# A change to a kernel

A Trainium2 kernel in Tile. Each change is traced through the code before it is run; then its result is given, and at the end why.

## The inputs

From the reference program:

~~~python
D_MODEL = 1024
BATCH = 1
SEQ = 2048
DEPTH = 1
DEC_BATCH = 8
DEC_SEQ = 4
PAST_LEN = 2048
PAGE_SIZE = 128
MIX_W = D_MODEL
M_WIDTH = MIX_W // 2
M_HEADS = 4
M_DV = M_WIDTH // M_HEADS
M_DK = M_DV // 2
QK_W = 2 * M_HEADS * M_DK
CONV_W = 4
CHUNK = 128
A_WIDTH = MIX_W - M_WIDTH
A_HEADS = 8
A_HD = A_WIDTH // A_HEADS
A_KV = 2
A_GROUP = A_HEADS // A_KV
KV_W = A_KV * A_HD
WINDOW = 128
D_FF = 4 * D_MODEL
P_DIM = 256
PROJ_W = QK_W + 2 * M_WIDTH + 2 * M_HEADS + A_WIDTH + 2 * KV_W
EPS = 1e-6
kernel_name = "hymba_mlstm_swa_sink_decode_step"
F32 = jnp.float32
_drawn_inputs = setup_inputs
def setup_inputs(seed: int = 0) -> dict:
    key = jax.random.key(seed)
    ks = jax.random.split(key, 26)
    def nrm(k, shape, s):
        return jax.random.normal(k, shape, F32) * s
    def gain(k, width):
        return 1.0 + 0.1 * jax.random.normal(k, (DEPTH, width), F32)
    b_i = nrm(ks[0], (DEPTH, M_HEADS), 0.1)
    b_f = 3.0 + nrm(ks[1], (DEPTH, M_HEADS), 0.5)
    return {
        'x_prompt': nrm(ks[2], (BATCH, SEQ, D_MODEL), 1.0),
        'x_sample': nrm(ks[3], (DEC_BATCH, DEC_SEQ, D_MODEL), 1.0),
        'p_prompt': nrm(ks[4], (DEPTH, BATCH, SEQ, P_DIM), 1.0),
        'p_sample': nrm(ks[5], (DEPTH, DEC_BATCH, DEC_SEQ, P_DIM), 1.0),
        'state_mlstm_c': nrm(ks[6], (DEPTH, DEC_BATCH, M_HEADS, M_DK, M_DV), 0.5),
        'state_mlstm_n': nrm(ks[7], (DEPTH, DEC_BATCH, M_HEADS, M_DK), 1.0),
        'state_mlstm_m': nrm(ks[8], (DEPTH, DEC_BATCH, M_HEADS), 1.0),
        'state_mlstm_conv': nrm(ks[9], (DEPTH, DEC_BATCH, CONV_W - 1, QK_W), 1.0),
        'cache_swa_k': nrm(ks[10], (DEPTH, DEC_BATCH, WINDOW, A_KV, A_HD), 1.0),
        'cache_swa_v': nrm(ks[11], (DEPTH, DEC_BATCH, WINDOW, A_KV, A_HD), 1.0),
        'norm_mix_pre': gain(ks[12], D_MODEL),
        'w_in': nrm(ks[13], (DEPTH, D_MODEL, PROJ_W), D_MODEL ** -0.5),
        'b_gates': jnp.concatenate([b_i, b_f], axis=-1),
        'conv_w': nrm(ks[14], (DEPTH, CONV_W, QK_W), CONV_W ** -0.5),
        'mlstm_norm': gain(ks[15], M_WIDTH),
        'attn_sinks': nrm(ks[16], (DEPTH, A_HEADS), 1.0),
        'attn_norm': gain(ks[17], A_WIDTH),
        'w_out': nrm(ks[18], (DEPTH, MIX_W, D_MODEL), MIX_W ** -0.5),
        'norm_mix_post': gain(ks[19], D_MODEL),
        'norm_ffn_pre': gain(ks[20], D_MODEL),
        'w_up': nrm(ks[21], (DEPTH, D_MODEL, D_FF), D_MODEL ** -0.5),
        'w_down': nrm(ks[22], (DEPTH, D_FF, D_MODEL), D_FF ** -0.5),
        'norm_ffn_post': gain(ks[23], D_MODEL),
        'w_pgate': nrm(ks[24], (DEPTH, D_MODEL, D_MODEL), D_MODEL ** -0.5),
        'w_pproj': nrm(ks[25], (DEPTH, P_DIM, D_MODEL), P_DIM ** -0.5),
    }
def setup_inputs(seed=0):
    import zlib
    import numpy as np
    out = dict(_drawn_inputs(seed))
    spreads = {}
    factors = {}
    for name, (base, spread) in spreads.items():
        noise = np.random.default_rng([zlib.crc32(name.encode()), seed]).standard_normal(out[name].shape)
        drawn = base * np.exp(spread * noise) if base else spread * noise
        out[name] = __import__('jax').numpy.asarray(drawn.astype(out[name].dtype))
    for name, factor in factors.items():
        out[name] = (out[name] * factor).astype(out[name].dtype)
    return out
~~~

## The kernel

This version passes the check below. Parts that the changes do not touch are left out, as marked.

~~~python
from contextlib import ExitStack
import numpy as np
import concourse.bass as bass
import concourse.tile as tile
from concourse import mybir
from concourse._compat import with_exitstack
F32 = mybir.dt.float32
F32R = mybir.dt.float32r
BF16 = mybir.dt.bfloat16
AF = mybir.ActivationFunctionType
ALU = mybir.AluOpType
PSUM = bass.MemoryType.PSUM
DRAM = bass.MemoryType.DRAM
P = 128
D = 1024
SEQ = 2048
NB = SEQ // P
KT = D // P
DB = 8
DT = 4
NS = DB * DT
MH = 4
MK = 64
MV = 128
AH = 8
AD = 64
WIN = 128
FF = 4096
PD = 256
EPS = 1e-6
BIG = 1e30
O_QK, O_V, O_O, O_G, O_QA, O_KA, O_VA = 0, 512, 1024, 1536, 1544, 2056, 2184
CHUNKS = ((0, 1, 2), (3, 4, 5), (6, 7, 8), (9, 10, 11), (12, 13), (14, 15))
GROUPS = (
# ... lines 35 to 38 left out
CMAX = 3
HS = NS // 2
UW = CMAX * P
WT = 528
FS = 2
QB = 5
SPACE = 6.0
MPACE = 3.0
GBUF = 2
UENG = "d", "d", "ppp", "ppp", "", "p", "pp"
FAST = 4, 2, 2
TSP = 1.4
WBUF = 5
WIDE = 4
DECW = 20.0
DECF = 1.0
UPW = 7.0, 7.0
UPS = 2.8, 3.5
XTW = 2.5, 2.5
XTS = 2.8, 2.8
LBUF = 3
MIXW = 6.0
LODVE = 2
STEPS = FF // (FS * P)
LOOK = 0
LOOKR = 0
def shape_constants():
# ... lines 66 to 82 left out
    kp = np.concatenate([np.tile(np.arange(WIN), DB), WIN + np.tile(np.arange(DT), DB)])
# ... lines 84 to 106 left out
    return np.ascontiguousarray(a, np.float32), np.ascontiguousarray(b, np.float32)
def bc(ap, axis, n):
    v = ap.unsqueeze(axis)
    shape = list(v.shape)
    shape[axis] = n
    return v.broadcast_to(tuple(shape))
class Flow:
    def __init__(self, tc):
        self.tc, self.pe, self.t, self.sides = tc, tc.nc.tensor, 0.0, []
    def issue(self, ins, out, x, passes):
        self.tc.keep_in_program_order(ins)
        n = 1
        for d in list(out.shape)[1:]:
            n *= d
        us = max(0.107, passes * n / 2400.0)
        self.t += us / 2 if out.shape[0] == 64 and passes == 4 else us
    def matmul(self, out, lhsT, rhs, start, stop):
        ins = self.pe.matmul(out, lhsT, rhs, start=start, stop=stop)
        self.issue(ins, out, rhs, 1 if rhs.dtype == F32R else 4)
    def transpose(self, out, src, ident):
        self.issue(self.pe.transpose(out, src, ident), out, src, 2)
    def side(self):
        s = Side()
        self.sides.append(s)
        return s
    def step(self, s):
        while s.gens:
            try:
                s.ready = self.t + next(s.gens[0])
                return
            except StopIteration:
                s.gens.pop(0)
    def tick(self):
        for s in self.sides:
            if s.gens and s.ready <= self.t:
                self.step(s)
    def wait(self, us):
        end = self.t + us
        while self.t < end:
            r = [s.ready for s in self.sides if s.gens]
            t = min(r + [end])
            if t >= end:
                self.t = end
                return
            self.t = max(self.t, t)
            self.tick()
    def drain(self, s):
        while s.gens:
            if s.ready > self.t:
                self.wait(s.ready - self.t)
            self.step(s)
class Side:
    def __init__(self):
        self.gens, self.ready = [], 0.0
    def add(self, gen):
        self.gens.append(gen)
@with_exitstack
def hybrid_layer(ctx: ExitStack, tc: tile.TileContext, A, O):
# ... lines 165 to 181 left out
    const = ctx.enter_context(tc.tile_pool(name="const", bufs=1))
    dram = ctx.enter_context(tc.tile_pool(name="dram", bufs=1, space=DRAM))
    ps_mm = ctx.enter_context(tc.tile_pool(name="ps_mm", bufs=3, space=PSUM))
    ps_s = ctx.enter_context(tc.tile_pool(name="ps_s", bufs=2, space=PSUM))
    ps_m = ctx.enter_context(tc.tile_pool(name="ps_m", bufs=2, space=PSUM))
    ps_o = ctx.enter_context(tc.tile_pool(name="ps_o", bufs=1, space=PSUM))
    def psum(pool_, nm):
        return pool_.tile([P, 512], F32, tag="ps", name=nm)
    def split(hi, lo, src):
        act.copy(hi, src)
        dve.tensor_tensor(lo, src, hi.bitcast(F32), ALU.subtract)
    def split_gain(hi, lo, src, g):
        n = src.shape[2]
        t = jp.tile([P, 4, P], F32, tag="g", name="g" + tname(), bufs=GBUF)[: src.shape[0], : src.shape[1], :n]
        dve.tensor_tensor(t, src, bc(g, 2, n), ALU.mult)
        act.copy(hi, t)
        dve.tensor_tensor(lo, t, hi.bitcast(F32), ALU.subtract)
# ... lines 199 to 201 left out
    def weng():
        nonlocal turns
        turns += 1
        return dve if turns % LODVE == 0 else pool
    def wsplit(hi, lo, src, eng=None):
        act.copy(hi, src)
        (eng or weng()).tensor_tensor(lo, src, hi.bitcast(F32), ALU.subtract)
    class Ring:
        def __init__(self, es, nm, raws, pairs):
            self.nm = nm
            self.raw = es.enter_context(tc.tile_pool(name=nm + "raw", bufs=raws))
            self.pair = es.enter_context(tc.tile_pool(name=nm + "pair", bufs=pairs))
            self.n = 0
            self.plan, self.ready = None, []
        def product(self, i, src):
            if i == 0:
                self.n += 1
                self.blocks = []
                for e in range(2):
                    t = self.wide.tile([P, KT // 2, 2 * P], F32, tag="w", name=f"{self.nm}b{self.n}{e}")
# ... lines 222 to 236 left out
        def block(self, src, eng):
            self.n += 1
            v = []
            for t in "hl":
                t = self.pair.tile([P, WT], F32R, tag=t, name=f"{self.nm}{t}{self.n}")
                v.append(t[:, :512].rearrange("p (k n) -> p k n", k=4))
            wsplit(*v, src, eng)
            return v
        def take(self, n=1):
            while len(self.ready) < n + (LOOK if n > 2 else LOOKR):
                make = next(self.plan, None)
                if make is None:
                    break
                self.ready.append(make())
            out, self.ready = self.ready[:n], self.ready[n:]
            return out
        def tiles(self):
            self.n += 1
            r = self.raw.tile([P, WT], F32, tag="r", name=f"{self.nm}r{self.n}")
            h = self.pair.tile([P, WT], F32R, tag="h", name=f"{self.nm}h{self.n}")
            l = self.pair.tile([P, WT], F32R, tag="l", name=f"{self.nm}l{self.n}")
            return r, h, l
        def row(self, src, n):
            r, h, l = self.tiles()
            dma(r[:, :n], src)
            wsplit(h[:, :n], l[:, :n], r[:, :n])
            return h, l
        def heads(self, src, j, n):
            r, h, l = self.tiles()
            for s in range(2):
                o = s * 256 + j * AD
                dma(r[s * AD : (s + 1) * AD, :n], src[o : o + AD])
            wsplit(h[:, :n], l[:, :n], r[:, :n])
            return h, l
        def multi(self, srcs, kn, n):
            r, h, l = self.tiles()
            v = [t[:, : kn * n].rearrange("p (k n) -> p k n", k=kn) for t in (r, h, l)]
            for off, w, s in srcs:
                dma(v[0][:, :, off : off + w], s)
            wsplit(h[:, : kn * n], l[:, : kn * n], r[:, : kn * n])
            return v[1], v[2]
        def pairs(self, segs):
            r, h, l = self.tiles()
            v = r[:, :512].rearrange("p (k n) -> p k n", k=2)
            for off, src in segs:
                dma(v[:, :, off : off + 128], src)
            rv = r[:, :512].rearrange("p (k s j c) -> p k s j c", k=2, s=2, j=2)
            hv, lv = (t[:, :512].rearrange("p (k j s c) -> p k j s c", k=2, s=2, j=2) for t in (h, l))
            for s in range(2):
                wsplit(hv[:, :, :, s], lv[:, :, :, s], rv[:, :, s])
            return [t[:, :512].rearrange("p (k n) -> p k n", k=2) for t in (h, l)]
    small = ctx.enter_context(tc.tile_pool(name="small", bufs=6))
    ring = Ring(ctx, "w", 5, 7)
    def rows2(k, o, n):
        return w_in[k * P : (k + 2) * P, o : o + n].rearrange("(k p) n -> p k n", p=P)
# ... lines 292 to 337 left out
    tpA = ctx.enter_context(tc.tile_pool(name="tpA", bufs=1))
    jp = ctx.enter_context(tc.tile_pool(name="jp", bufs=1))
    es_proj = ExitStack()
    xpool = es_proj.enter_context(tc.tile_pool(name="xpool", bufs=3))
    xq = {}
    def load_x(src, n, nm):
        x = xpool.tile([P, D], F32, tag="x", name=nm)
        dma(x[:n], src)
        return x
    xq[0] = load_x(xp[0:P, :], P, "x0")
    nca = A["const_a"].shape[1]
    ident = const.tile([P, P], F32, name="ident")
    dma(ident, A["const_a"][:, 0:P])
    nhalf = const.tile([P, 1], F32, name="nhalf")
    pool.memset(nhalf, -0.5)
    ones = const.tile([P, 1], F32, name="ones")
    pool.memset(ones, 1.0)
    rsa = const.tile([P, NB], F32, name="rsa")
    rq = const.tile([P, NB + 1, 2], F32, name="rq")
    prow = const.tile([32, P], F32, name="prow")
    pcol = const.tile([P, 32], F32, name="pcol")
# ... lines 359 to 361 left out
    bi = const.tile([MH, 2], F32, name="bi")
    sink = const.tile([P, AH], F32, name="sink")
# ... lines 364 to 377 left out
    def row_rstd(x, n, dim, tag, nm):
        t = small.tile([P, 3], F32, tag="rs" + tag, name=nm + "t")
        junk = jp.tile([P, D], BF16, tag="j", name=nm + "j", bufs=2)
        act.activation(junk[:n, :dim], x, AF.Square, accum_out=t[:n, 0:1])
        dve.tensor_scalar(t[:n, 1:2], t[:n, 0:1], 1.0 / dim, EPS, ALU.mult, ALU.add)
        pool.tensor_tensor(t[:n, 2:3], t[:n, 1:2], nhalf[:n], ALU.pow)
        return t[:, 2:3]
    class Chunk:
        def __init__(self, pool_, nm):
            self.h, self.l = (
                [pool_.tile([P, KT // 2, UW], F32R, tag=f"{t}{e}", name=f"{nm}{t}{e}") for e in range(2)]
                for t in "hl"
            )
        def at(self, k, c):
            return self.h[k // 4][:, k % 4, c], self.l[k // 4][:, k % 4, c]
        def part(self, e, c):
            return self.h[e][:, :, c], self.l[e][:, :, c]
    def transpose_split(src, hi, lo, pool_, nm, g=None):
        n = src.shape[1] // P
        v = psum(pool_, nm + "t")[:, : n * P].rearrange("p (k t) -> p k t", k=n)
        for i in range(n):
            pe.transpose(v[:, i], src[:, i * P : (i + 1) * P], ident)
        if g is None:
            split(hi, lo, v)
        else:
            split_gain(hi, lo, v, g)
    def transpose_split_s(src, st, nk, pool_, nm, g=None):
        pt = psum(pool_, nm + "t")
        v = pt[:, : nk * NS].rearrange("p (k t) -> p k t", k=nk)
        for i in range(nk):
            pe.transpose(v[:, i], src[:NS, i * P : (i + 1) * P], ident[:NS, :NS])
        parts = st[:, :nk, 0:NS], st[:, :nk, NS : 2 * NS]
        if g is None:
            split(*parts, v)
        else:
            split_gain(*parts, v, g)
    def mm3(ps, a, b, start, stop):
        pe.matmul(ps, a[0], b[0], start=start, stop=False)
        pe.matmul(ps, a[0], b[1], start=False, stop=False)
        pe.matmul(ps, a[1], b[0], start=False, stop=stop)
    def mm2s(ps, st, w, start, stop):
        pe.matmul(ps[:64], st, w[0], start=start, stop=False)
        pe.matmul(ps[:64], st, w[1], start=False, stop=stop)
    def join2(dst, src, tmp):
        act.copy(tmp, src[NS : 2 * NS])
        dve.tensor_tensor(dst, src[:NS], tmp, ALU.add)
    yd = [[dram.tile([P, 512], F32, name=f"yd{b}{e}") for e in range(2)] for b in range(NB)]
    yds = [dram.tile([NS, 512], F32, name=f"yds{e}") for e in range(2)]
    x1d = [dram.tile([P, D], F32, name=f"x1d{b}") for b in range(NB)]
    x1ds = dram.tile([NS, D], F32, name="x1ds")
    es1 = ExitStack()
    keep = es1.enter_context(tc.tile_pool(name="keep", bufs=1, side="right"))
    cst = keep.tile([P, nca - P], F32, name="cst")
# ... lines 431 to 433 left out
    gpre = keep.tile([P, D], F32, name="gpre")
    dma(gpre, A["norm_mix_pre"][0:1, :].broadcast_to((P, D)))
    zsd = dram.tile([NS, 2312], F32, name="zsd")
    Z_V, Z_O, Z_QK, Z_QA, Z_G, Z_KA, Z_VA = 0, 512, 1024, 1536, 2048, 2056, 2184
    hist0 = keep.tile([P, 4, 3], F32, name="hist0")
    pool.memset(hist0, 0.0)
    zero = keep.tile([MH, P], F32, name="zero")
    pool.memset(zero, 0.0)
    pm = es1.enter_context(tc.tile_pool(name="pm", bufs=1, side="right"))
    sm = es1.enter_context(tc.tile_pool(name="sm", bufs=2, side="right"))
    es0 = ExitStack()
    pw = es0.enter_context(tc.tile_pool(name="pw", bufs=1, side="right"))
    sw = es0.enter_context(tc.tile_pool(name="sw", bufs=2, side="right"))
    cv_pool = es_proj.enter_context(tc.tile_pool(name="cv", bufs=2))
    def norm_x(x, n, nm):
        r = row_rstd(x[:n], n, D, "x", nm)
        dve.scalar_tensor_tensor(x[:n], x[:n], r[:n], gpre[:n], ALU.mult, ALU.mult)
    stS = None
    def sample_evac(ps, n, zoff, nm):
        t = cv_pool.tile([NS, 512], F32, tag="se", name=nm + "se", bufs=1)
        join2(t[:, :n], ps[:, :n], t[:, :n])
        dma(zsd[:, zoff : zoff + n], t[:, :n])
    C = None
# ... lines 457 to 459 left out
    def fetch(ci):
        for b in CHUNKS[ci]:
            if b > 0:
                xq[b] = load_x(xp[b * P : (b + 1) * P, :], P, f"x{b}")
                norm_x(xq[b], P, f"x{b}")
        if ci == len(CHUNKS) - 1:
            xq["s"] = load_x(xs, NS, "xs")
            norm_x(xq["s"], NS, "xs")
    chunk = None
    def transpose_x(x, blocks, i, e, pool_):
        hs = slice(e * 512, e * 512 + 512)
        c = slice(i * P, (i + 1) * P)
        transpose_split(xq[blocks[i]][:, hs], *x.part(e, c), pool_, f"x{blocks[i]}{e}")
    def project(ci, blocks):
        nonlocal hist, stS, chunk
        nb = len(blocks)
        W = nb * P
# ... lines 477 to 480 left out
        def samp(w, n, zoff, nm):
            ps = psum(ps_mm, "sp" + nm)
            for k in range(KT):
                mm2s(ps[:, :n], stS[:, k], w(k), k == 0, k == KT - 1)
            sample_evac(ps, n, zoff, nm)
            pe.tick()
        def by2(ts):
            return lambda k: (ts[k // 2][0][:, k % 2], ts[k // 2][1][:, k % 2])
# ... lines 489 to 491 left out
        Kh = pw.tile([P, 2, (CMAX + 1) * P], F32R, tag="Kh", name=f"Kh{ci}", bufs=2)
        Kl = pw.tile([P, 2, (CMAX + 1) * P], F32R, tag="Kl", name=f"Kl{ci}", bufs=2)
# ... lines 494 to 499 left out
        def window_keys(i):
            b = blocks[i]
            kd = pw.tile([P, 2, 2, AD], F32, tag="kd", name=f"kd{b}", bufs=2)
            dve.tensor_copy(kd, bc(r["gv"][i][:, 8:136].rearrange("p (s c) -> p s c", s=2), 2, 2))
            pk = psum(ps_m, f"pk{b}")
            pk3 = pk[:, : 2 * P].rearrange("p (s t) -> p s t", s=2)
            for s in range(2):
                pe.transpose(pk3[:, s], kd[:, s].rearrange("p e c -> p (e c)"), ident)
            split(Kh[:, :, cols(i + 1)], Kl[:, :, cols(i + 1)], pk3)
        def gates_values(i):
            b = blocks[i]
            ps = psum(ps_mm, f"gv{b}")
            for k in range(KT):
                mm3(ps[:, :264], x.at(k, cols(i)), wg(k), k == 0, k == KT - 1)
                pe.tick()
            gv = pw.tile([P, 264], F32, tag="gv", name=f"gvs{b}", bufs=2 * CMAX + 1)
            act.copy(gv, ps[:, :264])
            r["gv"].append(gv)
            pe.tick()
# ... lines 519 to 529 left out
        if sample:
            stS = keep.tile([P, KT, 2 * NS], F32R, name="stS")
# ... lines 532 to 540 left out
        for half in range(2):
            wa = by2(ring.take(4))
            for m in (2 * half, 2 * half + 1):
# ... lines 544 to 551 left out
                t = pw.tile([P, 2, CMAX * P], F32R, tag="qa", name=f"qas{ci}{m}", bufs=QB)
# ... lines 553 to 569 left out
        nh = pm.tile([P, 4, 3], F32, tag="hist", name=f"hist{ci}", bufs=2)
        r["qk"] = []
        for half in range(2):
            wq = by2(ring.take(4))
            for m in (2 * half, 2 * half + 1):
# ... lines 575 to 580 left out
                u = cv_pool.tile([P, 3 + CMAX * P], F32, tag="u", name=f"u{ci}{m}")
# ... lines 582 to 584 left out
                acc = cv_pool.tile([P, CMAX * P], F32, tag="acc", name=f"acc{ci}{m}")
# ... lines 586 to 588 left out
                th = cv_pool.tile([P, CMAX * P], F32, tag="th", name=f"th{ci}{m}", bufs=1)
# ... lines 590 to 594 left out
                t = pm.tile([P, CMAX * P], F32, tag="qk", name=f"qks{ci}{m}", bufs=QB)
# ... lines 596 to 600 left out
        for nm, zoff in (("v", Z_V), ("o", Z_O)):
# ... lines 602 to 623 left out
            for i, b in enumerate(blocks):
                ps = pss[i]
                if nm == "v":
                    t = pm.tile([P, MH, 130], F32, tag="v", name=f"vs{b}", bufs=CMAX)
# ... lines 628 to 630 left out
                else:
                    t = pm.tile([P, 512], F32, tag="o", name=f"os{b}", bufs=CMAX)
# ... lines 633 to 640 left out
    def gate_logs(fx, t1):
        act.activation(t1, fx, AF.Abs)
        act.activation(t1, t1, AF.Exp, scale=-1.0)
        act.activation(t1, t1, AF.Ln, bias=1.0)
        dve.scalar_tensor_tensor(fx, fx, 0.0, t1, ALU.min, ALU.subtract)
    def gates(ci, blocks, r):
        nb = len(blocks)
        W = nb * P
        R = pm.tile([MH, 4, CMAX * P], F32, tag="R", name=f"R{ci}")
# ... lines 650 to 658 left out
    def gate_scans(ci, blocks, r):
        nonlocal mprev
        nb = len(blocks)
        W = nb * P
        R = r["R"]
        lf, bt = R[:, 1], R[:, 3]
        Mt = pm.tile([MH, CMAX * P], F32, tag="Mt", name=f"Mt{ci}")
        mp = pm.tile([MH, CMAX + 1], F32, tag="mp", name=f"mp{ci}", bufs=2)
# ... lines 667 to 685 left out
        mbd = dram.tile([MH, CMAX * P], F32, tag="mbd", name=f"mbd{ci}", bufs=2)
        act.dma_start(mbd[:, :W], Mt[:, :W])
        r["mbd"] = mbd
    def gate_columns(ci, blocks, r):
        nb = len(blocks)
        W = nb * P
        R = r["R"]
        b3 = lambda ap: ap.rearrange("p (n t) -> p n t", t=P)
        pc = psum(ps_m, f"pc{ci}")
        pv = pc[:, : nb * 16].rearrange("p (n q) -> p n q", q=16)
        for i in range(nb):
            for q in range(4):
                pe.transpose(pv[:, i, q * 4 : q * 4 + 4], R[:, q, i * P : (i + 1) * P], ident[:MH, :MH])
        for pr in range(2):
            pe.matmul(
                pc[:, 64 + 4 * pr : 64 + 4 * pr + nb],
                selp[:MH, pr, :],
                b3(R[:, 1, :W])[:, :, P - 1],
                start=True,
                stop=True,
            )
        col = pm.tile([P, 72], F32, tag="col", name=f"col{ci}", bufs=2)
        dve.tensor_copy(col[:, : nb * 16], pc[:, : nb * 16])
        dve.tensor_copy(
            col[:, 64:72].rearrange("p (r n) -> p r n", r=2)[:, :, :nb],
            pc[:, 64:72].rearrange("p (r n) -> p r n", r=2)[:, :, :nb],
        )
        r["col"] = col
    def mlstm_finish(num, e_col, sig, y, n, nm):
        t = small.tile([P, 24], F32, tag="fin", name=nm + "f", bufs=2)
        den = num[:n, :, 128]
        dve.scalar_tensor_tensor(t[:n, 0:4], den, -1.0, den, ALU.mult, ALU.max)
        dve.scalar_tensor_tensor(t[:n, 4:8], e_col, 8.0, t[:n, 0:4], ALU.mult, ALU.max)
        dve.reciprocal(t[:n, 8:12], t[:n, 4:8])
        junk = jp.tile([P, MV], BF16, tag="jm", name=nm + "jm")
        for h in range(MH):
            act.activation(junk[:n], num[:n, h, 0:MV], AF.Square, scale=t[:n, 8 + h : 9 + h], accum_out=t[:n, 12 + h : 13 + h])
        dve.tensor_scalar(t[:n, 16:20], t[:n, 12:16], 1.0 / MV, EPS, ALU.mult, ALU.add)
        pool.tensor_tensor(t[:n, 20:24], t[:n, 16:20], nhalf[:n].broadcast_to((n, 4)), ALU.pow)
        dve.tensor_tensor(t[:n, 20:24], t[:n, 20:24], t[:n, 8:12], ALU.mult)
        for h in range(MH):
            c = slice(h * MV, (h + 1) * MV)
            dve.scalar_tensor_tensor(y[:n, c], num[:n, h, 0:MV], t[:n, 20 + h : 21 + h], sig[:n, c], ALU.mult, ALU.mult)
    def mlstm_chunk(r, blocks):
        nonlocal C
        qk, col = r["qk"], r["col"]
        rows = lambda h: slice((h % 2) * MK, (h % 2) * MK + MK)
        cq = lambda i, q, h: col[:, i * 16 + q * 4 + h : i * 16 + q * 4 + h + 1]
        Ws = {}
        def weights(i):
            Wt = sm.tile([P, MH, P], F32, tag="Wt", name=f"Wt{blocks[i]}")
            dma(Wt, bc(r["mbd"][:, i * P : (i + 1) * P], 0, P))
            dve.tensor_tensor(Wt, Wt, bc(mask, 1, MH), ALU.add)
            for h in range(MH):
                act.activation(Wt[:, h], Wt[:, h], AF.Exp, bias=cq(i, 0, h), scale=-1.0)
            Ws[i] = Wt
        todo = []
        def finish():
            if todo and len(r.get("o", ())) == len(blocks):
                i, num = todo.pop(0)
                y = sm.tile([P, 512], F32, tag="ym", name=f"ym{blocks[i]}")
                mlstm_finish(num, col[:, i * 16 + 8 : i * 16 + 12], r["o"][i], y, P, f"m{blocks[i]}")
                dma(yd[blocks[i]][0], y)
        weights(0)
        yield 3.0
        for i, b in enumerate(blocks):
            c = slice(i * P, (i + 1) * P)
            v = r["v"][i]
            if i + 1 < len(blocks):
                weights(i + 1)
            pK = psum(ps_m, f"mK{b}")
            for p in range(2):
                pe.transpose(pK[:, p * P : (p + 1) * P], qk[2 + p][:, c], ident)
            kw = sm.tile([P, MH, MK], F32, tag="kw", name=f"kw{b}")
            dve.tensor_tensor(
                kw, pK[:, 0:256].rearrange("p (h d) -> p h d", h=MH), bc(col[:, i * 16 + 12 : i * 16 + 16], 2, MK), ALU.mult
            )
            yield MPACE
            pS = [psum(ps_m, f"mS{b}{e}")[:, : 2 * P].rearrange("p (h t) -> p h t", h=2) for e in range(2)]
            for h in range(MH):
                pe.matmul(pS[h % 2][:, h // 2], qk[2 + h // 2][rows(h), c], qk[h // 2][rows(h), c], start=True, stop=True)
            Wt = Ws.pop(i)
            We = Wt.rearrange("p (g e) t -> p e g t", e=2)
            for e in range(2):
                dve.tensor_tensor(We[:, e], pS[e], We[:, e], ALU.mult)
            while len(todo) > 1:
                finish()
                yield 0.5
            num = sm.tile([P, MH, 130], F32, tag="num", name=f"num{b}")
            yield MPACE
            if C is not None:
                pX = [psum(ps_m, f"mX{b}{p}").rearrange("p (h t) -> p h t", h=2) for p in range(2)]
                for h in range(MH):
                    pe.matmul(pX[h % 2][:, h // 2, :130], qk[h // 2][rows(h), c], C[rows(h), h // 2], start=True, stop=True)
                for h in range(MH):
                    dve.tensor_scalar(num[:, h], pX[h % 2][:, h // 2, :130], cq(i, 1, h), None, ALU.mult)
                yield MPACE
            pI = [psum(ps_m, f"mI{b}{p}").rearrange("p (h t) -> p h t", h=2) for p in range(2)]
            for h in range(MH):
                pe.matmul(pI[h // 2][:, h % 2, :130], Wt[:, h], v[:, h], start=True, stop=True)
            for p in range(2):
                n_ = num[:, 2 * p : 2 * p + 2]
                if C is None:
                    act.copy(n_, pI[p][:, :, :130])
                else:
                    dve.tensor_tensor(n_, pI[p][:, :, :130], n_, ALU.add)
            yield MPACE
            pU = psum(ps_m, f"mU{b}").rearrange("p (h t) -> p h t", h=2)
            for h in range(MH):
                pe.matmul(pU[rows(h), h // 2, :130], kw[:, h], v[:, h], start=True, stop=True)
            Cn = sm.tile([P, 2, 130], F32, tag="C", name=f"C{b}")
            for p in range(2):
                if C is None:
                    dve.tensor_copy(Cn[:, p], pU[:, p, :130])
                else:
                    dve.scalar_tensor_tensor(
                        Cn[:, p], C[:, p], col[:, 64 + 4 * p + i : 65 + 4 * p + i], pU[:, p, :130], ALU.mult, ALU.add
                    )
            C = Cn
            todo.append((i, num))
            finish()
            yield MPACE
        while todo:
            finish()
            yield 0.5
    def swa_chunk(r, blocks):
        units = [(i, j) for i in range(len(blocks)) for j in range(4)]
        sinks = sink.rearrange("p (s j) -> p s j", s=2)
        S, T, pos, ts = {}, {}, {}, {}
        start = lambda i: P if blocks[i] == 0 else 0
        def scores(i, j):
            b, lo = blocks[i], start(i)
            if j == 0:
                ts[i] = sw.tile([P, 32], F32, tag="swt", name=f"swt{b}")
            t = ts[i]
            pS = psum(ps_s, f"aS{b}{j}").rearrange("p (s k) -> p s k", s=2)
            ks = slice(i * P + lo, i * P + 2 * P)
            for s in range(2):
                q = r["qa"][j][:, s, i * P : (i + 1) * P]
                pe.matmul(pS[:, s, lo:], q, r["Kh"][:, s, ks], start=True, stop=False)
                pe.matmul(pS[:, s, lo:], q, r["Kl"][:, s, ks], start=False, stop=True)
            s_ = sw.tile([P, 2, 2 * P + 2], F32, tag="s", name=f"s{b}{j}", bufs=3)
            pool.tensor_copy(s_[:, :, 2 * P : 2 * P + 1], sinks[:, :, j : j + 1])
            mx, nm, sm, rd = (t[:, q * 8 + 2 * j : q * 8 + 2 * j + 2] for q in range(4))
            for s in range(2):
                h = 4 * s + j
                dve.tensor_tensor_reduce(
                    s_[:, s, lo : 2 * P], pS[:, s, lo:], bias[:, j, lo:], 1.0 if s == 0 else 0.0625, sink[:, h : h + 1], ALU.add, ALU.max, mx[:, s : s + 1]
                )
            dve.tensor_scalar(nm, mx, -1.0, None, ALU.mult)
            for s in range(2):
                e_ = s_[:, s, lo : 2 * P + 1]
                act.activation(e_, e_, AF.Exp, bias=nm[:, s : s + 1], accum_out=sm[:, s : s + 1])
            dve.reciprocal(rd, sm)
            for s in range(2):
                e_ = s_[:, s, lo : 2 * P]
                dve.tensor_scalar(e_, e_, rd[:, s : s + 1], None, ALU.mult)
            S[i, j] = s_
        def turn(i, j):
            b, k0 = blocks[i], start(i) // P
            s_ = S.pop((i, j))
            pT = psum(ps_s, f"aT{b}{j}").rearrange("p (s k q) -> p s k q", s=2, k=2)
            pt = sw.tile([P, 2, 2, P], F32, tag="pt", name=f"pt{b}{j}")
            for s in range(2):
                for k in range(k0, 2):
                    pe.transpose(pT[:, s, k], s_[:, s, k * P : (k + 1) * P], ident)
            act.copy(pt[:, :, k0:], pT[:, :, k0:])
            T[i, j] = pt
        def values(i, j):
            b, k0 = blocks[i], start(i) // P
            if j == 0:
                pos[i] = psum(ps_o, f"aO{b}").rearrange("p (j q) -> p j q", j=4)
            pO, pt = pos[i], T.pop((i, j))
            for k in range(k0, 2):
                vw = r["gv"][i] if k else prev["va"]
                for s in range(2):
                    vs = slice(136 + s * AD, 136 + (s + 1) * AD)
                    pe.matmul(pO[s * AD : (s + 1) * AD, j], vw[:, vs], pt[:, s, k], start=k == k0, stop=k == 1)
            if j < 3:
                return
            prev["va"] = r["gv"][i]
            y = sw.tile([P, 512], F32, tag="ya", name=f"ya{b}")
            act.copy(y.rearrange("p (j q) -> p j q", j=4), pO)
            dma(yd[b][1], y)
            sq = sw.tile([P, 512], F32, tag="ya", name=f"sq{b}")
            act.activation(sq.rearrange("p (j q) -> p j q", j=4), pO, AF.Square)
            ss = sw.tile([P, P], F32, tag="ss", name=f"ss{b}", bufs=1)
            dve.tensor_reduce(ss, sq.rearrange("p (j q) -> p q j", j=4), mybir.AxisListType.X, ALU.add)
            sums.append((i, ss))
        def rstd(i, ss):
            b, t = blocks[i], ts[i]
            pR = psum(ps_m, f"aR{b}")
            pe.matmul(pR[:, 0:1], ss, ones, start=True, stop=True)
            dve.tensor_scalar(t[:, 0:1], pR[:, 0:1], 1.0 / 512, EPS, ALU.mult, ALU.add)
            pool.tensor_tensor(rsa[:, b : b + 1], t[:, 0:1], nhalf, ALU.pow)
        sums = []
        for n in range(len(units) + 3):
            while sums:
                rstd(*sums.pop())
            if 2 <= n < len(units) + 2:
                values(*units[n - 2])
            if 1 <= n < len(units) + 1:
                turn(*units[n - 1])
            if n < len(units):
                scores(*units[n])
            yield SPACE
    NCB = 808
    def decode_mlstm(sp):
        cb = sp.tile([P, NCB], F32, name="cb")
# ... lines 895 to 900 left out
        zqk = sp.tile([NS, 512], F32, name="zqk")
        dma(zqk, zsd[:, Z_QK : Z_QK + 512])
        zg = sp.tile([NS, 2 * MH], F32, name="zg")
# ... lines 904 to 911 left out
        hrow = sp.tile([DB * 3, 512], F32, name="hrow")
# ... lines 913 to 918 left out
        u = sp.tile([P, 4, DB, 7], F32, name="su")
        dve.tensor_copy(u[:, :, :, 0:3], ph[:, 0:96].rearrange("p (m b j) -> p m b j", m=4, b=DB))
        dve.tensor_copy(u[:, :, :, 3:7], ph[:, 128:256].rearrange("p (m b j) -> p m b j", m=4, b=DB))
        acc = sp.tile([P, 4, DB, DT], F32, name="sacc")
# ... lines 923 to 926 left out
        th = sp.tile([P, 4, DB, DT], F32, name="sth")
        act.activation(th, acc, AF.Tanh)
        qk = sp.tile([P, 4, NS], F32, name="sqk")
        qk4 = qk.rearrange("p m (b t) -> p m b t", b=DB)
        dve.scalar_tensor_tensor(qk4, th, 1.0, acc, ALU.add, ALU.mult)
        pg = psum(ps_s, "dpg")
# ... lines 933 to 935 left out
        mps = sp.tile([MH, DB], F32, name="mps")
        dma(mps, A["state_mlstm_m"].rearrange("l b h -> h (l b)"))
        lf = sp.tile([MH, 2, NS], F32, name="slf")
# ... lines 939 to 944 left out
        R = sp.tile([MH, 5, NS], F32, name="sR")
# ... lines 946 to 949 left out
        mnew = sp.tile([MH, 2, DB], F32, name="mnew")
        dve.tensor_tensor(mnew[:, 0], v3(bt)[:, :, DT - 1], v3(Mt)[:, :, DT - 1], ALU.add)
        dma(O[10].rearrange("l b h -> h (l b)"), mnew[:, 0])
        dve.tensor_tensor(v3(R[:, 1]), bc(mps, 2, DT), v3(Mt), ALU.subtract)
        dve.scalar_tensor_tensor(R[:, 2], bt, -1.0, Mt, ALU.mult, ALU.subtract)
        dve.tensor_tensor(v3(R[:, 3]), v3(R[:, 0]), v3(Mt)[:, :, DT - 1 : DT].broadcast_to((MH, DB, DT)), ALU.subtract)
# ... lines 956 to 963 left out
        col = sp.tile([NS, 16], F32, name="scol")
        dve.tensor_copy(col, pc[:NS, 0:16])
        dec8 = sp.tile([DB, MH], F32, name="dec8")
# ... lines 967 to 971 left out
        dec = sp.tile([P, 16], F32, name="sdec")
# ... lines 973 to 977 left out
        Wt = sp.tile([NS, MH, NS], F32, name="sW")
# ... lines 979 to 981 left out
        rows = lambda h: slice((h % 2) * MK, (h % 2) * MK + MK)
        pS = [psum(ps_s, f"dpS{e}")[:NS, : 2 * NS].rearrange("p (h t) -> p h t", h=2) for e in range(2)]
        for h in range(MH):
            pe.matmul(pS[h % 2][:, h // 2], qk[rows(h), 2 + h // 2], qk[rows(h), h // 2], start=True, stop=True)
        We = Wt.rearrange("p (g e) t -> p e g t", e=2)
# ... lines 987 to 989 left out
        va = sp.tile([NS, MH, 130], F32, name="sva")
# ... lines 991 to 993 left out
        num = sp.tile([NS, MH, 130], F32, name="snum")
# ... lines 995 to 1003 left out
        q2 = sp.tile([NS, MH, 2, MK], F32, name="sq2")
        for e in range(2):
            dve.tensor_copy(q2[:, :, e], pq[:NS, 0:256].rearrange("p (h d) -> p h d", h=MH))
        kw = sp.tile([NS, MH, MK], F32, name="skw")
# ... lines 1008 to 1012 left out
        qm = sp.tile([P, MH, 4, NS], F32, name="sqm")
        for h in range(MH):
            dve.tensor_tensor(qm[:, h], bc(pq2[:, h * NS : (h + 1) * NS], 1, 4), qmask, ALU.mult)
        cs = sp.tile([P, 4, MH, 130], F32, name="scs")
# ... lines 1017 to 1037 left out
        so = sp.tile([NS, 512], F32, name="sso")
# ... lines 1039 to 1041 left out
        y = sp.tile([NS, 512], F32, name="sym")
        mlstm_finish(num, col[:, 8:12], so, y, NS, "dm")
        dma(yds[0], y)
        for h in range(MH):
            km = sp.tile([NS, DB, MK], F32, tag="skm", name=f"skm{h}", bufs=1)
# ... lines 1047 to 1067 left out
    def decode_swa(sp):
        nk = DB * WIN + NS
        bias_s = sp.tile([P, nk], F32, name="bias_s")
        dma(bias_s, A["const_b"][:, NCB : NCB + nk])
        zqa = sp.tile([NS, 512], F32, name="zqa")
        dma(zqa, zsd[:, Z_QA : Z_QA + 512])
        zkv = sp.tile([NS, 256], F32, name="zkv")
        dma(zkv, zsd[:, Z_KA : Z_KA + 256])
        y = sp.tile([NS, 512], F32, name="sya")
        kc = sp.tile([WIN, DB, 128], F32, name="skc")
        vc = sp.tile([WIN, DB, 128], F32, name="svc")
        dma(kc, A["cache_swa_k"].rearrange("l b s k d -> s (l b) (k d)"))
        dma(vc, A["cache_swa_v"].rearrange("l b s k d -> s (l b) (k d)"))
        snk = sp.tile([P, 2], F32, name="ssnk")
# ... lines 1082 to 1090 left out
        qt = sp.tile([AD, 2, P], F32, name="sqt")
# ... lines 1092 to 1094 left out
        for kv in range(2):
            kts = sp.tile([AD, nk], F32, tag="skts", name=f"skts{kv}", bufs=1)
# ... lines 1097 to 1106 left out
            s_ = sp.tile([P, nk], F32, tag="sss", name=f"sss{kv}", bufs=1)
            t = sp.tile([P, 8], F32, tag="sst", name=f"sst{kv}", bufs=2)
# ... lines 1109 to 1128 left out
            pts = sp.tile([P, 9, P], F32, tag="spts", name=f"spts{kv}", bufs=1)
# ... lines 1130 to 1151 left out
    def decode():
        yield DECW
        for dec in (decode_mlstm, decode_swa):
            with tc.tile_pool(name=dec.__name__, bufs=1, side="right", reuse_waits="tile") as sp:
                for us in dec(sp):
                    yield DECF * us
    for ci, blocks in enumerate(CHUNKS):
# ... lines 1159 to 1165 left out
    tpB = es2.enter_context(tc.tile_pool(name="tpB", bufs=1, reuse_waits="tile"))
    fpA = es2.enter_context(tc.tile_pool(name="fpA", bufs=3, reuse_waits="tile"))
    fpB = es2.enter_context(tc.tile_pool(name="fpB", bufs=3, reuse_waits="tile"))
    gp = es2.enter_context(tc.tile_pool(name="gp", bufs=1, reuse_waits="tile"))
    es_lp = ExitStack()
    lp = es_lp.enter_context(tc.tile_pool(name="lp", bufs=LBUF, reuse_waits="tile"))
    def open_lp():
        nonlocal es_lp, lp
        es_lp = ExitStack()
        lp = es_lp.enter_context(tc.tile_pool(name="lp", bufs=LBUF, side="right", reuse_waits="tile"))
    def gain(src, nm):
        g = gp.tile([P, D], F32, tag="g", name=nm)
        dma(g, src[0:1, :].broadcast_to((P, D)))
        return g
    gpost, gffn = gain(A["norm_mix_post"], "gpost0"), None
    def load(src, n, nm):
        t = lp.tile([P, D], F32, tag="ld", name=nm)
        dma(t[:n], src)
        return t
    ms = {}
    def finished(b, half, g, scale):
        n, nm = tok(b)
        if half == 0:
            ms[b] = small.tile([P, 6], F32, tag="ms", name=f"ms{nm}", bufs=8)
        v = f[b][:n, half * 512 : half * 512 + 512]
        junk = jp.tile([P, D], BF16, tag="j", name=f"j{nm}{half}", bufs=2)
        act.activation(junk[:n, :512], v, AF.Square, scale=scale, accum_out=ms[b][:n, half : half + 1])
        eng = (pool, dve)[half]
        eng.tensor_tensor(v, v, g[:n, half * 512 : half * 512 + 512], ALU.mult)
    def residual(b, rs, x):
        n, nm = tok(b)
        for half in range(2):
            hs = slice(half * 512, half * 512 + 512)
            dve.scalar_tensor_tensor(f[b][:n, hs], f[b][:n, hs], rs, x[:n, hs], ALU.mult, ALU.add)
    def rstd(b):
        n, nm = tok(b)
        t = ms[b]
        dve.tensor_scalar(t[:n, 2:3], t[:n, 0:1], t[:n, 1:2], EPS, ALU.add, ALU.add)
        pool.tensor_tensor(t[:n, 3:4], t[:n, 2:3], nhalf[:n], ALU.pow)
        return t[:n, 3:4]
    def tok(b):
        return (NS, "s") if b == "s" else (P, f"{b}")
# ... lines 1208 to 1210 left out
    def chunk_tile(ci, nm):
        return Chunk(tpA if ci == 0 else tpB, nm)
    def join_s(dst, ps, w, nm):
        t = lp.tile([P, D], F32, tag="ld", name=nm + "j")
        join2(dst, ps[:, :w], t[:NS, :w])
    def post_mix(b, src, x1dst):
        n, nm = tok(b)
        i = NB if b == "s" else b
        x = load(src, n, f"xr{nm}")
        residual(b, rstd(b), x)
        dma(x1dst, f[b][:n])
        junk = jp.tile([P, D], BF16, tag="j", name=f"ju{nm}", bufs=2)
        t = ms[b]
        act.activation(junk[:n], f[b][:n], AF.Square, scale=1.0 / 32, accum_out=t[:n, 4:5])
        dve.tensor_scalar(t[:n, 5:6], t[:n, 4:5], EPS, None, ALU.add)
        dve.reciprocal(rq[:n, i, 0:1], t[:n, 5:6])
        dve.tensor_scalar(rq[:n, i, 1:2], rq[:n, i, 0:1], 1.0 / 32, None, ALU.mult)
    def mix_load(gi, ci, c, sample):
        x = yt[ci] = chunk_tile(ci, f"yt{gi}{ci}")
        sample = sample and ci == 0
        if sample:
            yt["s"] = sp2.tile([P, KT, 2 * NS], F32R, tag="s", name="sy2")
        todo = [(i, b, lp.tile([P, D], F32, tag="ld", name=f"y_{b}"), yd[b]) for i, b in enumerate(c)]
        if sample:
            todo.append((None, "s", lp.tile([P, D], F32, tag="ld", name="y_s"), yds))
# ... lines 1236 to 1248 left out
    def mix_mm(gi, ci, c, sample):
        x = yt[ci]
        sample = sample and ci == 0
        for b in c:
            f[b] = (fpA if ci == 0 else fpB).tile([P, D], F32, tag="f", name=f"f{b}")
        if sample:
            f["s"] = fpA.tile([P, D], F32, tag="f", name="fs")
# ... lines 1256 to 1312 left out
    cvo = sm.tile([3, 512], F32, tag="ym", name="cvo")
# ... lines 1314 to 1318 left out
    hp = es2.enter_context(tc.tile_pool(name="hp", bufs=5, reuse_waits="tile"))
    wp = es2.enter_context(tc.tile_pool(name="wp", bufs=WBUF, reuse_waits="tile"))
    sp2 = es2.enter_context(tc.tile_pool(name="sp2", bufs=2, reuse_waits="tile"))
# ... lines 1322 to 1324 left out
    def mlp(gi, chunks, sample):
        nonlocal gffn
        gffn = gain(A["norm_ffn_post"], f"gffn{gi}")
        G = f"{gi}"
        if sample:
            f["t"] = es2.enter_context(tc.tile_pool(name="ft", bufs=1, reuse_waits="tile")).tile(
                [P, KT, len(chunks[1]) * P + NS], F32, name="ft"
            )
        def up(s, ci, wu, hid):
            c = chunks[ci]
            W = len(c) * P + (HS if sample else 0)
            x = ut[ci]
            for ft in range(FS):
# ... lines 1338 to 1344 left out
                t = wp.tile([P, UW], F32, tag="re", name="re" + nm)[:, :W]
                hidden(s, ci, ft, t, ps[:, :W], hid)
                pe.tick()
        def hidden(s, ci, ft, t, src, hid):
            nm, W = f"{G}{s}{ci}{ft}", t.shape[1]
            act.activation(t, src, AF.Relu)
            act.square(t, t)
            hid[ci, ft] = [hp.tile([P, UW], F32R, tag=f"h{e}", name=f"h{e}{nm}") for e in "hl"]
            split(*(y[:, :W] for y in hid[ci, ft]), t)
            if sample and ci == 1:
                for y, z in zip(hid[0, ft], hid[1, ft]):
                    pool.tensor_copy(z[:, W : W + HS], y[:, W - HS : W].bitcast(F32))
        def temp(nm, n):
            return ring.wide.tile([P, KT // 2, 2 * P], F32, tag="w", name=f"{nm}{G}")[:, :, :n]
        def sums():
            nonlocal X
            W = len(chunks[0]) * P + (HS if sample else 0)
            B = [[[y[:, :, :W] for y in ut[ci].part(e, slice(0, W))] for e in range(2)] for ci in range(2)]
            T = [[tp.tile([P, KT // 2, W], F32R, name=f"t{i}{e}{G}") for e in "hl"] for i in range(3)]
# ... lines 1364 to 1388 left out
            X = [*B[0], T[1], B[1][0], T[2], T[0], B[1][1]]
        def last_sum():
            n = X[3][0].shape[2] // 2
            for q in range(2):
                c = slice(q * n, (q + 1) * n)
                b12, b22 = [[y[:, :, c].bitcast(F32) for y in X[i]] for i in (3, 6)]
                h, l = [y[:, :, c] for y in X[3]]
                t, t3 = [temp(f"tl{i}{q}", n) for i in range(2)]
                dve.tensor_tensor(t, b22[0], b12[0], ALU.subtract)
                dve.tensor_tensor(t3, b22[1], b12[1], ALU.subtract)
                dve.tensor_tensor(t3, t3, t, ALU.add)
                act.copy(h, t3)
                dve.tensor_tensor(l, t3, h.bitcast(F32), ALU.subtract)
        def up_both(s, X, hid):
            W = X[0][0].shape[2]
            nm = f"{G}{s}"
            turn = iter(X)
            def product(n):
                ps = psum(ps_s, f"up{nm}{n}")[:, :W]
                w, x = ring.take()[0], next(turn)
                for k in range(4):
                    mm3(ps, [t[:, k] for t in w], [t[:, k] for t in x], k == 0, k == 3)
                    pe.tick()
                return ps
            t = [wp.tile([P, UW], F32, tag="re", name=f"re{nm}{n}")[:, :W] for n in range(4)]
# ... lines 1414 to 1429 left out
            def mm(i, ft):
                if ft == 0:
                    ps[i] = psum(ps_mm, f"dn{G}{s}{names[i]}")[:, : out(i).shape[1]]
                mm3(ps[i], w(i, ft), x(i, ft), ft == 0, ft == FS - 1)
                pe.tick()
# ... lines 1435 to 1446 left out
        def down(s, ci, half, wd, hid):
            c = chunks[ci]
            if sample and ci == 1:
                W = len(c) * P + NS
# ... lines 1451 to 1463 left out
        def down_weights():
            return [[t[:, :512] for t in w] for w in ring.take(FS)]
        X = None
        for s in range(STEPS):
# ... lines 1468 to 1480 left out
            if s == FAST[gi] - 1:
# ... lines 1482 to 1484 left out
                tp = es_t.enter_context(tc.tile_pool(name="tp", bufs=1, side="right", reuse_waits="tile"))
                ring.wide = es_t.enter_context(tc.tile_pool(name="wide", bufs=WIDE, side="right", reuse_waits="tile"))
# ... lines 1487 to 1504 left out
    def post_ffn(b, x1src):
        n, nm = tok(b)
        i = NB if b == "s" else b
        x = load(x1src, n, f"x1_{nm}")
        rs = rstd(b)
        dve.tensor_tensor(rs, rs, rq[:n, i, 0:1], ALU.mult)
        residual(b, rs, x)
    def finish(b, half, pg, pv, n, nm):
        hs = slice(half * 512, half * 512 + 512)
        t = gw.tile([P, 512], F32, tag="sg", name=f"sg{nm}{half}")
        act.activation(t[:n], pg, AF.Tanh, scale=0.5)
        dve.scalar_tensor_tensor(t[:n], t[:n], 1.0, pv, ALU.add, ALU.mult)
        o = gw.tile([P, 512], F32, tag="ot", name=f"ot{nm}{half}")
        dve.scalar_tensor_tensor(o[:n], t[:n], 0.5, f[b][:n, hs], ALU.mult, ALU.add)
        dst = y_s[:, hs] if b == "s" else y_p[b * P : (b + 1) * P, hs]
        dma(dst, o[:n])
    def gate_post(gi, ci, c, sample):
# ... lines 1522 to 1544 left out
        if sample:
            xt["s"] = sp2.tile([P, KT, 2 * NS], F32R, tag="s", name="sx2")
            transpose_split_s(f["s"], xt["s"], KT, ps_m, "xts")
    def gate_embed(gi, ci, c, sample):
        ph = gw.tile([P, 2, CMAX * P], F32R, tag="ph", name=f"ph{gi}{ci}")
        pl = gw.tile([P, 2, CMAX * P], F32R, tag="pl", name=f"pl{gi}{ci}")
        xt["p", ci] = (ph, pl)
        sample = sample and ci == 1
        for i, b in enumerate(c):
            t = gw.tile([P, PD], F32, tag="p", name=f"p{b}")
# ... lines 1555 to 1557 left out
        if sample:
            t = gw.tile([P, PD], F32, tag="p", name="ps")
            dma(t[:NS], ps_in)
            xt["ps"] = gw.tile([P, 2, 2 * NS], F32R, tag="sp", name="sp_", bufs=1)
            transpose_split_s(t, xt["ps"], 2, ps_m, "pts")
    def gate_mm(gi, ci, c, sample, ready):
        banks = (ps_s, ps_s, ps_o)
        sample = sample and ci == 1
        for half in range(2):
# ... lines 1567 to 1569 left out
            def embed():
# ... lines 1571 to 1577 left out
                if sample:
# ... lines 1579 to 1581 left out
                    jv = gw.tile([P, 512], F32, tag="jv", name=f"jv{half}", bufs=1)
# ... lines 1583 to 1604 left out
            if sample:
                jg = gw.tile([P, 512], F32, tag="jg", name=f"jg{half}", bufs=1)
                join_s(jg[:NS], pgS, 512, f"jg{half}")
                finish("s", half, jg[:NS], jv[:NS], NS, "s")
    for gi, chunks in enumerate(GROUPS):
# ... lines 1610 to 1621 left out
        for ci in mlp(gi, chunks, sample):
            if ci == 0:
                es_gw = ExitStack()
                gw = es_gw.enter_context(tc.tile_pool(name="gw", bufs=2, reuse_waits="tile"))
                tsp.add(gate_embed(*part[0]))
                tsp.add(gate_post(*part[0]))
        def first_ready():
            pe.drain(tsp)
            tsp.add(gate_embed(*part[1]))
            tsp.add(gate_post(*part[1]))
# ... lines 1632 to 1639 left out
_INS = [
# ... lines 1641 to 1645 left out
_OUTS = [
# ... lines 1647 to 1650 left out
def kernel(**inputs):
# ... lines 1652 to 1658 left out
    for name, a in named.items():
        arrays[f"in_{name}_dram"] = a
        ins[name] = nc.dram_tensor(f"in_{name}_dram", a.shape, mybir.dt.from_np(a.dtype), kind="ExternalInput").ap()
    outs = [
        nc.dram_tensor(f"out_{i}_dram", shape, F32, kind="ExternalOutput").ap() for i, shape in enumerate(_OUTS)
# ... lines 1664 to 1669 left out
~~~

## The check

Each version is built for the chip and then run in the instruction-level simulator with its race detector on. The run must end, and the outputs must be finite and agree with the reference within bounds. A version can fail by a data race, a semaphore race, a deadlock, NaN or inf, wrong values, a read of memory that it has not written, or a refusal by the build. The simulator fills memory that was never written with NaN and refuses most reads of bytes that still belong to an earlier tile. Tile gives a tile its slot at its first write; tiles of one tag take their slots in the order in which the code first writes them, while other ready work may be reordered; a deadlock over slots is found when the kernel is built.

## Change 1, to the kernel above

~~~diff
--- before.py
+++ after.py
@@ -450,7 +450,7 @@
         dve.scalar_tensor_tensor(x[:n], x[:n], r[:n], gpre[:n], ALU.mult, ALU.mult)
     stS = None
     def sample_evac(ps, n, zoff, nm):
-        t = cv_pool.tile([NS, 512], F32, tag="se", name=nm + "se", bufs=1)
+        t = jp.tile([P, 4, P], F32, tag="g", name=nm + "se", bufs=GBUF).rearrange("p k n -> p (k n)")[:NS]
         join2(t[:, :n], ps[:, :n], t[:, :n])
         dma(zsd[:, zoff : zoff + n], t[:, :n])
     C = None
@@ -746,8 +746,18 @@
                 y = sm.tile([P, 512], F32, tag="ym", name=f"ym{blocks[i]}")
                 mlstm_finish(num, col[:, i * 16 + 8 : i * 16 + 12], r["o"][i], y, P, f"m{blocks[i]}")
                 dma(yd[blocks[i]][0], y)
+        def scores(i):
+            c = slice(i * P, (i + 1) * P)
+            pS = [psum(ps_m, f"mS{blocks[i]}{e}")[:, : 2 * P].rearrange("p (h t) -> p h t", h=2) for e in range(2)]
+            for h in range(MH):
+                pe.matmul(pS[h % 2][:, h // 2], qk[2 + h // 2][rows(h), c], qk[h // 2][rows(h), c], start=True, stop=True)
+            We = Ws[i].rearrange("p (g e) t -> p e g t", e=2)
+            for e in range(2):
+                dve.tensor_tensor(We[:, e], pS[e], We[:, e], ALU.mult)
         weights(0)
         yield 3.0
+        scores(0)
+        yield MPACE
         for i, b in enumerate(blocks):
             c = slice(i * P, (i + 1) * P)
             v = r["v"][i]
@@ -761,13 +771,9 @@
                 kw, pK[:, 0:256].rearrange("p (h d) -> p h d", h=MH), bc(col[:, i * 16 + 12 : i * 16 + 16], 2, MK), ALU.mult
             )
             yield MPACE
-            pS = [psum(ps_m, f"mS{b}{e}")[:, : 2 * P].rearrange("p (h t) -> p h t", h=2) for e in range(2)]
-            for h in range(MH):
-                pe.matmul(pS[h % 2][:, h // 2], qk[2 + h // 2][rows(h), c], qk[h // 2][rows(h), c], start=True, stop=True)
+            if i + 1 < len(blocks):
+                scores(i + 1)
             Wt = Ws.pop(i)
-            We = Wt.rearrange("p (g e) t -> p e g t", e=2)
-            for e in range(2):
-                dve.tensor_tensor(We[:, e], pS[e], We[:, e], ALU.mult)
             while len(todo) > 1:
                 finish()
                 yield 0.5
@@ -777,8 +783,9 @@
                 pX = [psum(ps_m, f"mX{b}{p}").rearrange("p (h t) -> p h t", h=2) for p in range(2)]
                 for h in range(MH):
                     pe.matmul(pX[h % 2][:, h // 2, :130], qk[h // 2][rows(h), c], C[rows(h), h // 2], start=True, stop=True)
-                for h in range(MH):
-                    dve.tensor_scalar(num[:, h], pX[h % 2][:, h // 2, :130], cq(i, 1, h), None, ALU.mult)
+                for e in range(2):
+                    w = col[:, i * 16 + 4 + e : i * 16 + 8 : 2]
+                    dve.tensor_tensor(num[:, e::2], pX[e][:, :, :130], bc(w, 2, 130), ALU.mult)
                 yield MPACE
             pI = [psum(ps_m, f"mI{b}{p}").rearrange("p (h t) -> p h t", h=2) for p in range(2)]
             for h in range(MH):
@@ -824,7 +831,7 @@
                 q = r["qa"][j][:, s, i * P : (i + 1) * P]
                 pe.matmul(pS[:, s, lo:], q, r["Kh"][:, s, ks], start=True, stop=False)
                 pe.matmul(pS[:, s, lo:], q, r["Kl"][:, s, ks], start=False, stop=True)
-            s_ = sw.tile([P, 2, 2 * P + 2], F32, tag="s", name=f"s{b}{j}", bufs=3)
+            s_ = sw.tile([P, 2, 2 * P + 2], F32, tag="s", name=f"s{b}{j}", bufs=4)
             pool.tensor_copy(s_[:, :, 2 * P : 2 * P + 1], sinks[:, :, j : j + 1])
             mx, nm, sm, rd = (t[:, q * 8 + 2 * j : q * 8 + 2 * j + 2] for q in range(4))
             for s in range(2):
@@ -879,13 +886,13 @@
             dve.tensor_scalar(t[:, 0:1], pR[:, 0:1], 1.0 / 512, EPS, ALU.mult, ALU.add)
             pool.tensor_tensor(rsa[:, b : b + 1], t[:, 0:1], nhalf, ALU.pow)
         sums = []
-        for n in range(len(units) + 3):
+        for n in range(len(units) + 4):
             while sums:
                 rstd(*sums.pop())
+            if 3 <= n < len(units) + 3:
+                values(*units[n - 3])
             if 2 <= n < len(units) + 2:
-                values(*units[n - 2])
-            if 1 <= n < len(units) + 1:
-                turn(*units[n - 1])
+                turn(*units[n - 2])
             if n < len(units):
                 scores(*units[n])
             yield SPACE
~~~

### Trace

1. Hunks in order.
 - `sample_evac`: the tile moves from `cv_pool` tag "se" (1 slot, [32,512]) to `jp` tag "g" (GBUF=2, [P,4,P]), flattened and cut to 32 rows.
 - `mlstm_chunk`: a local `scores(i)` holds the QK matmuls (two `ps_m` banks) and the DVE product into `Ws[i]`. `scores(0)` plus one yield come before the loop.
 - The loop calls `scores(i + 1)` where the block's own scores stood, then `Ws.pop(i)`.
 - The `pX` scaling: four `tensor_scalar` become two `tensor_tensor` with `num[:, e::2]` and a stride-2 column of `col`.
 - `swa_chunk`: tag "s" goes from 3 to 4 slots. `turn` runs two steps and `values` three steps behind `scores`; the loop has 4 extra steps instead of 3.

2. `sample_evac` shapes. [P,4,P] is 4*128 = 512 contiguous floats, so `"p k n -> p (k n)"` gives [128,512] and `[:NS]` gives [32,512]. The callers' n is at most 512, since the PSUM tile has 512 columns. `join2` first has ACT write `t[:, :n]` from PSUM partitions 32..63, then DVE writes `src[:32] + tmp` over the same elements. The DMA to `zsd` reads exactly `:n`. All reads follow writes under the same handle, and the DVE operand in place starts at the same address in and out. One operand is PSUM and one SBUF, which is legal.

3. Could tag "g" close a slot cycle? `split_gain` writes t, reads it twice at once and drops it. The evacuation tile ends with its DMA, which depends only on the ACT and DVE operations before it. No user of "g" holds a slot while asking for a second, so two slots circulate. `jp` is opened before `es_proj` and lives through `ctx`, so it is open at every call. The shape equals the tag's existing [P,4,P].

4. Space. "se" gave back 512*4 = 2048 bytes. "s" gains 2*258*4 = 2064 bytes. Net growth is 16 bytes, or 32 with rounding, while both pools are open; "g" already has two slots of 2048 bytes. The full total cannot be formed from the printed lines, but the pairing is almost even.

5. `scores(0)`: are its inputs ready? `weights(0)` sets `Ws[0]`: DMA, mask add, Exp. After `yield 3.0` it reads `qk[0..3]`. The old code's `pK` transposes at the same point in the generator read `qk[2]` and `qk[3]`, and the list is filled in order 0..3, so all four names exist. `rows`, `cq` and `qk` are defined above it, and `c` inside is local.

6. Loop by hand, 3 blocks. i=0: `weights(1)` sets `Ws[1]`, `pK`, kw, yield; `scores(1)` multiplies `Ws[1]`; `Ws.pop(0)` returns the tile already multiplied by `scores(0)`. i=1: `weights(2)`, then `scores(2)`, pop 1. i=2: neither call is made (2+1 < 3 false), pop 2. Each Wt is multiplied exactly once, after its Exp and before `pI` reads `Wt[:, h]`. For a two-block chunk: `scores(0)`, `scores(1)`, done.

7. Slots of "Wt" (sm, 2). At i=1 the tile for block 2 takes block 0's slot; block 0's last reader is the `pI` matmul of i=0, issued earlier. Does holding `pS` close a cycle? `scores(i+1)` matmuls fill both `ps_m` banks; their release needs the DVE product, which needs Exp(i+1), which needs the DMA of `Wt(i+1)`, which needs the slot of `Wt(i-1)`, released by a PE instruction earlier in program order. The chain only points backwards, so `pX` gets its banks.

8. PSUM across yields. In every step of `mlstm_chunk` each `ps_m` tile is written and read before the next yield, including `scores(0)` before its `yield MPACE`. Other users (`pk`, `pR`, `pc`) in between therefore find only tiles whose readers are already traced. Each matmul in `pS` has `start=True` and `stop=True` and accumulates nothing later; clearing the bank's bits loses no data, as the Trainium skill's PSUM page states. Heads of one parity share a bank and the same row group, as before, so no row-tile pair meets in one bank.

9. The scaling. `pX[h % 2][:, h // 2]` holds head h. For e=0, `num[:, 0::2]` is heads 0,2 and `pX[0][:, 0..1]` is heads 0,2; the scalars are columns i*16+4 and +6, that is q=1 with h=0,2. For e=1: heads 1,3, columns i*16+5 and +7, since the stop is i*16+8. Shapes are [128,2,130] on all three, `bc(w, 2, 130)` making [128,2,1] into [128,2,130] with step 0. One PSUM input, one SBUF input, SBUF output: legal on VectorE, under the limit of one PSUM tensor input. `num[:, e::2]` keeps dim 0 whole, so partitions stay in dim 0. With numpy counting, 1::2 over 4 has two elements. Both products are fp32, so values match. The four heads are all written before the `pI` add reads them.

10. `swa_chunk`, 12 units, n in 0..15. n=0: `scores(0)`. n=1: `scores(1)`. n=2: `turn(0)`, `scores(2)`. n=3: `values(0)`, `turn(1)`, `scores(3)`. n=7: `values(4)`, `turn(5)`, `scores(7)`. n=13: `values(10)`, `turn(11)`. n=14: `values(11)`, which appends to `sums`. n=15: `rstd` drains it. For 8 units the last values is at n=10, rstd at n=11, and the range ends at 11. Nothing is dropped.

11. Slots there. "s": when `scores(n)` writes, units n-1 and n-2 are the recent ones, and n-2 has just been turned; four slots are enough. "pt": `turn(n-2)` comes after `values(n-3)`, so one is live out of two. `ps_s`: turn then scores, each evacuated in its own step. `ps_o`: block i is filled at n=4i+3..4i+6 and block i+1 starts at 4i+7, after ACT's copies of the former.

12. Tag "swt" has 2 slots: does the added lag break it? `ts[i]` is last used by `rstd(i)` at the start of n=4i+7. `ts[i+2]` is first written at `scores(i+2, 0)`, n=4i+8. The release still precedes it, by one step. "ss" with one slot: written at 4i+6, read at 4i+7, next at 4i+10. "gv": 7 slots cover the current 3, the next 3 and `prev["va"]`. `prev["va"]` is set at j=3 of block i and read at j=0 of block i+1, order kept.

13. Could the longer generators (3 µs for mlstm, 6 µs for swa, in Flow time) put a late PE read behind PE work that needs the slot? The qk tag has 5 slots and the next chunk's second tile retakes one of this chunk's four, of which `qk[0]` and `qk[1]` are last read by `pX` of the last block. That read moves by one MPACE. A stuck qk write would hold "th" (1 slot) and then back up towards `ps_mm`. The drains that bound this are in omitted lines; the shift is small against a chunk's tens of µs. It remains the one open risk, together with the near-even space sum.

14. Weighing. No printed line shows a fault: indices, slot turnover and loop ends all close. The riskiest new access is the DVE product into `Ws[i + 1]` one block early, closed by `weights(i + 1)` at the head of the same iteration. Next is the "swt" slot, closed by `rstd` running one step before `scores(i+2, 0)`. The expectation is that the version passes.

Verdict before the run: it passes the check (chance of passing: 83 in 100).

### Result

The version passed the check. It also gave the right result on a Trainium2 chip.

## Why change 1 passed

A near version deadlocked:

~~~text
DeadlockException: Deadlock detected!
Tile u12_2229 (needed by I-2230, InstTensorCopy from kernel.py::582) is waiting for a slot of tag 'u' of pool 'cv' (bufs=2); all of that tag's slots are held by u10_2113, u11_2166.
Tile swt2_1361 (needed by I-1369, InstCustomDveAnt from kernel.py::839) is waiting for a slot of tag 'swt' of pool 'sw' (bufs=2); all of that tag's slots are held by swt0_648, swt1_992.
Tile wh44_1732 (needed by I-1736, InstTensorCopy from kernel.py::207) is waiting for a slot of tag 'h' of pool 'wpair' (bufs=7); all of that tag's slots are held by wh37_1424, wh38_1431, wh39_1438, wh40_1445, wh41_1705, wh42_1714, wh43_1723.
[cut]
~~~

From that version to this one:

~~~diff
--- before.py
+++ after.py
@@ -888,6 +888,6 @@
         sums = []
         for n in range(len(units) + 4):
-            if len(sums) > 1 or n == len(units) + 3:
-                rstd(*sums.pop(0))
+            while sums:
+                rstd(*sums.pop())
             if 3 <= n < len(units) + 3:
                 values(*units[n - 3])
~~~

The pass rests on slot turnover in `swa_chunk` after `values` slipped a step. A tag that the lag tightens is "swt", two slots. `rstd` last uses `ts[i]`. `values` with j=3 appends to `sums` at n=4i+6, and `while sums: rstd(*sums.pop())` empties the list at n=4i+7. `scores(i+2, 0)` first writes the tile two blocks on at n=4i+8, so the slot is released one step ahead. "ss", one slot, is written at 4i+6, read at 4i+7 and next needed at 4i+10.

The near version ran `rstd` only when `len(sums) > 1`, or at the last step. Block 0 waits until block 1 is appended at n=10, so `rstd(0)` comes at n=11, after `scores(2, 0)` at n=8. The message shows this: swt2 waits while swt0 and swt1 hold both slots. The PE instructions are kept in code order (`keep_in_program_order`), which makes the release depend on later work; the message's "u" and "wh" entries are likely work stuck behind it. That tiles of one tag are first written in code order comes from the check's text; that a slot is freed only after its tile's last use is not stated there, but the holders named in the message fit it.

The trace in hindsight. The forecast was right, and step 12 decided it, with `rstd(i)` at 4i+7 against 4i+8. Step 10's trips also recount correctly: 16 steps for 12 units, 12 steps for 8. 

Step 5's fill order of the `qk` list, step 13's drains and step 4's total rest on left-out lines. The result settles the space question and the open qk-slot doubt for this version. The chip run gave the right result as well. The near version's late `rstd` is the fault that the build reported. By the code its single `if` also pops only one of the two entries left at the last step, so the last block of each chunk would never get its `rstd`. The passing version's `while sums` has neither fault.

To carry over. When a software pipeline gains a step of lag, recount for each tag when the last reader of tile i is issued against the first write of the tile that retakes its slot, including helpers deferred through a list such as `sums`.
